# A change to a kernel

A Trainium2 kernel in Tile. Each change is traced through the code before it is run; then its result is given, and at the end why.

## The inputs

From the reference program:

~~~python
D_MODEL = 2048
BATCH = 1
SEQ = 256
DEPTH = 2
N_RET_HEADS = 8
RET_HEAD_DIM = 128
RET_WIDTH = N_RET_HEADS * RET_HEAD_DIM
N_MLA_HEADS = 8
MLA_NOPE_DIM = 128
MLA_ROPE_DIM = 64
MLA_QK_DIM = MLA_NOPE_DIM + MLA_ROPE_DIM
MLA_V_DIM = 128
MLA_Q_RANK = 512
MLA_KV_RANK = 512
MLA_WIDTH = N_MLA_HEADS * MLA_V_DIM
MIX_WIDTH_A = RET_WIDTH + MLA_WIDTH
SPLIT_A = (RET_WIDTH, 2 * RET_WIDTH, 3 * RET_WIDTH,
           3 * RET_WIDTH + MLA_Q_RANK,
           3 * RET_WIDTH + MLA_Q_RANK + MLA_KV_RANK,
           3 * RET_WIDTH + MLA_Q_RANK + MLA_KV_RANK + MLA_ROPE_DIM)
IN_WIDTH_A = SPLIT_A[-1] + MIX_WIDTH_A
CONV_WIDTH = D_MODEL
CONV_KERNEL = 31
IN_WIDTH_C = 3 * CONV_WIDTH
CHUNK = 128
Q_BLOCK = 128
ROPE_BASE = 10000.0
EPS = 1e-6
N_EVEN = (DEPTH + 1) // 2
N_ODD = DEPTH // 2
kernel_name = 'hybrid_retention_mla_conformer'
_drawn_inputs = setup_inputs
def setup_inputs(seed: int = 0) -> dict:
    key = jax.random.key(seed)
    ks = jax.random.split(key, 24)
    f32 = jnp.float32
    def nrm(k, shape, scale):
        return jax.random.normal(k, shape, f32) * scale
    def gain(k, shape):
        return 1.0 + 0.02 * jax.random.normal(k, shape, f32)
    x = jax.random.normal(ks[0], (BATCH, SEQ, D_MODEL), f32)
    offs = jax.random.randint(ks[1], (BATCH, 1), 0, 1024, dtype=jnp.int32)
    positions = offs + jnp.arange(SEQ, dtype=jnp.int32)[None, :]
    E, O = N_EVEN, N_ODD
    return {
        'x': x,
        'positions': positions,
        'a_norm_g': gain(ks[2], (E, D_MODEL)),
        'a_w_in': nrm(ks[3], (E, D_MODEL, IN_WIDTH_A), D_MODEL ** -0.5),
        'a_q_a_norm_g': gain(ks[4], (E, MLA_Q_RANK)),
        'a_w_q_b': nrm(ks[5], (E, MLA_Q_RANK, N_MLA_HEADS * MLA_QK_DIM), MLA_Q_RANK ** -0.5),
        'a_kv_a_norm_g': gain(ks[6], (E, MLA_KV_RANK)),
        'a_w_kv_b': nrm(ks[7], (E, MLA_KV_RANK, N_MLA_HEADS * (MLA_NOPE_DIM + MLA_V_DIM)), MLA_KV_RANK ** -0.5),
        'a_q_norm_g': gain(ks[8], (E, MLA_QK_DIM)),
        'a_k_norm_g': gain(ks[9], (E, MLA_QK_DIM)),
        'a_ret_norm_g': gain(ks[10], (E, RET_WIDTH)),
        'a_w_out': nrm(ks[11], (E, MIX_WIDTH_A, D_MODEL), MIX_WIDTH_A ** -0.5),
        'c_norm_g': gain(ks[12], (O, D_MODEL)),
        'c_w_in': nrm(ks[13], (O, D_MODEL, IN_WIDTH_C), D_MODEL ** -0.5),
        'c_conv_w': nrm(ks[14], (O, CONV_KERNEL, CONV_WIDTH), CONV_KERNEL ** -0.5),
        'c_conv_b': 0.02 * jax.random.normal(ks[15], (O, CONV_WIDTH), f32),
        'c_ln_g': gain(ks[16], (O, CONV_WIDTH)),
        'c_ln_b': 0.02 * jax.random.normal(ks[17], (O, CONV_WIDTH), f32),
        'c_w_out': nrm(ks[18], (O, CONV_WIDTH, D_MODEL), CONV_WIDTH ** -0.5),
    }
def setup_inputs(seed=0):
    import zlib
    import numpy as np
    out = dict(_drawn_inputs(seed))
    spreads = {}
    factors = {'a_norm_g': 3.225,
     'a_q_a_norm_g': 8.0,
     'a_kv_a_norm_g': 8.0,
     'a_q_norm_g': 8.0,
     'a_k_norm_g': 8.0,
     'a_ret_norm_g': 20.629,
     'c_norm_g': 6.096,
     'c_conv_b': 11.728,
     'c_ln_g': 26.868,
     'c_ln_b': 26.642}
    for name, (base, spread) in spreads.items():
        noise = np.random.default_rng([zlib.crc32(name.encode()), seed]).standard_normal(out[name].shape)
        drawn = base * np.exp(spread * noise) if base else spread * noise
        out[name] = __import__('jax').numpy.asarray(drawn.astype(out[name].dtype))
    for name, factor in factors.items():
        out[name] = (out[name] * factor).astype(out[name].dtype)
    return out
~~~

## The kernel

This version passes the check below. Parts that the changes do not touch are left out, as marked.

~~~python
from contextlib import ExitStack
import concourse.bass as bass
import concourse.bacc as bacc
import concourse.tile as tile
from concourse import mybir
F32 = mybir.dt.float32
F32R = mybir.dt.float32r
I32 = mybir.dt.int32
AF = mybir.ActivationFunctionType
ALU = mybir.AluOpType
AX = mybir.AxisListType
PSUM = bass.MemoryType.PSUM
P = 128
T = 256
D = 2048
KT = D // P
EPS = 1e-6
HEADS = 8
RKS = 4
NOPE = 128
ROPE = 64
QK = NOPE + ROPE
SCALE = QK ** -0.5
TAPS = 31
RVC = 272
TAP_RATE = 8
MAGIC = 12582912.0
TWO_PI = 6.283185307179586
C1 = 6.28125
C2 = 0.0019340515136718750
C3 = TWO_PI - C1 - C2
HALF_PI = 1.5707963267948966
PI_LO = 3.1415925
CA = dict(g=0, invp=16, sgn=17, inv=18)
CA_N = 18 + 32
CB = dict(qa=0, kva=4, ret=8, qn=16, kn=17, cg=18, cb=34, lg=50, lb=66, qr=82, kr=146, cw=210)
CB_1 = 210
CB_N = CB_1 + KT * TAPS
def body(ctx, tc, a):
    nc = tc.nc
    act = nc.scalar.activation
    V = nc.vector
    G = nc.gpsimd
    wpool = ctx.enter_context(tc.tile_pool(name="wpool", bufs=1))
    spool = ctx.enter_context(tc.tile_pool(name="spool", bufs=1))
    cpool = ctx.enter_context(tc.tile_pool(name="cpool", bufs=1))
    tpool = ctx.enter_context(tc.tile_pool(name="tpool", bufs=4))
    mpool = ctx.enter_context(tc.tile_pool(name="mpool", bufs=2))
    psm = ctx.enter_context(tc.tile_pool(name="psm", bufs=4, space=PSUM))
    psx = ctx.enter_context(tc.tile_pool(name="psx", bufs=4, space=PSUM))
    uid = [0]
    def nm(s):
        uid[0] += 1
        return f"{s}_{uid[0]}"
    def slot(i, dt=F32):
        return spool.tile([P, 2048], dt, tag=f"s{i}", name=nm(f"s{i}"))
    def tmp():
        return tpool.tile([P, 512], F32, tag="t", name=nm("t"))
    def small(n=16):
        return mpool.tile([P, n], F32, tag=f"m{n}", name=nm("m"), bufs=12)
    def mmps():
        return psm.tile([P, 512], F32, tag="mm", name=nm("mm"))
    def auxps():
        return psx.tile([P, 512], F32, tag="aux", name=nm("aux"))
    def ts(out, in0, s1, s2, op0, op1, eng=None):
        (eng or V).tensor_scalar(out=out, in0=in0, scalar1=s1, scalar2=s2, op0=op0, op1=op1)
    def tt(out, in0, in1, op, eng=None):
        (eng or V).tensor_tensor(out=out, in0=in0, in1=in1, op=op)
    def stt(out, in0, s, in1, op0, op1):
        V.scalar_tensor_tensor(out=out, in0=in0, scalar=s, in1=in1, op0=op0, op1=op1)
    def two(ap):
        return ap.rearrange("p (a t) -> p a t", a=2)
    def both(ap, n=2):
        return ap.unsqueeze(1).broadcast_to((ap.shape[0], n, ap.shape[1]))
    clock = [0]
    due = []
    def later(n, fn):
        due.append((clock[0] + n, len(due), fn))
    conv_on = [None]
    def tick():
        clock[0] += 1
        if conv_on[0]:
            conv_on[0]()
        while True:
            ready = [e for e in due if e[0] <= clock[0] and e[2] is not None]
            if not ready:
                return
            e = min(ready, key=lambda e: e[:2])
            due[e[1]] = (e[0], e[1], None)
            e[2]()
    def flush():
        while any(e[2] is not None for e in due):
            tick()
    class Stream:
        def __init__(self):
            self.units = []
            self.raw = {}
            self.hl = {}
            self.dma_n = 0
            self.prep_n = 0
        def add(self, ap, eng):
            self.units.append((ap, eng))
            return len(self.units) - 1
        def dma_to(self, u):
            while self.dma_n < min(u + 1, len(self.units)):
                i = self.dma_n
                ap = self.units[i][0]
                n = ap.shape[1]
                r = wpool.tile([P, n], F32, tag="raw", name=nm("raw"), bufs=3)
                nc.sync.dma_start(r[:, :], ap)
                self.raw[i] = r
                self.dma_n += 1
        def prep_to(self, j):
            while self.prep_n < min(j + 1, 2 * len(self.units)):
                i = self.prep_n
                u, h = divmod(i, 2)
                if h == 0:
                    self.dma_to(u + 2)
                ap, eng = self.units[u]
                n = ap.shape[1] // 2
                src = self.raw[u][:, h * n:(h + 1) * n]
                hi = wpool.tile([P, n], F32R, tag="whi", name=nm("whi"), bufs=5)
                lo = wpool.tile([P, n], F32R, tag="wlo", name=nm("wlo"), bufs=5)
                act(hi[:, :], src, AF.Copy)
                tt(lo[:, :], src, hi[:, :].bitcast(F32), ALU.subtract, eng)
                self.hl[i] = (hi, lo)
                self.prep_n += 1
        def half(self, u, h):
            j = 2 * u + h
            tick()
            self.prep_to(j + 4)
            return self.hl.pop(j)
    st = Stream()
    def mm3(ps, l, r, start, stop):
        (lh, ll), (rh, rl) = l, r
        mm = nc.tensor.matmul
        mm(ps, lh, rh, start=start, stop=False, skip_group_check=True)
        mm(ps, lh, rl, start=False, stop=False, skip_group_check=True)
        mm(ps, ll, rh, start=False, stop=stop, skip_group_check=True)
    def rs_chain(out, src, dim):
        n = out.shape[1]
        pn = out.shape[0]
        def t():
            return tmp()[:pn, :n] if n > 16 else small()[:pn, :n]
        v = t()
        ts(v, src, 1.0 / dim, EPS, ALU.mult, ALU.add)
        y = t()
        act(y, v, AF.Ln)
        act(y, y, AF.Exp, scale=-0.5)
        q = t()
        stt(q, y, -0.5, y, ALU.mult, ALU.mult)
        tt(q, q, v, ALU.mult)
        stt(out, q, 1.5, y, ALU.add, ALU.mult)
# ... lines 154 to 156 left out
    u_qk, u_b = {}, {}
    for h in range(HEADS):
        u_qk[h] = [st.add(a["w_in"][4 + 2 * h + i], V) for i in range(2)]
# ... lines 160 to 163 left out
    u_ab = [st.add(a["c_in"][i], G) for i in range(32)]
    u_cg = [st.add(a["c_in"][32 + i], G) for i in range(16)]
    u_co1 = [st.add(a["c_out1"][i], G) for i in range(8)]
    u_co2 = [st.add(a["c_out2"][i], G) for i in range(8)]
    ca = cpool.tile([P, CA_N], F32, name="ca")
    cb = cpool.tile([P, CB_N], F32, name="cb")
    ident = cpool.tile([P, P], F32, name="ident")
    amask = cpool.tile([P, T], F32, name="amask")
    ones = cpool.tile([P, P], F32, name="ones")
# ... lines 173 to 177 left out
    xl = [slot(4, F32R), slot(5, F32R)]
    def kk(tiles, k):
        return tiles[k // 8][:, (k % 8) * T:(k % 8 + 1) * T]
    for q in range(8):
# ... lines 182 to 187 left out
    def x_split(q):
        for k in range(2 * q, 2 * q + 2):
            g = ca[:, k:k + 1]
            act(kk(xh, k), kk(xr, k), AF.Copy, scale=g)
            stt(kk(xl, k), kk(xr, k), g, kk(xh, k).bitcast(F32), ALU.mult, ALU.subtract)
# ... lines 193 to 202 left out
    R = cpool.tile([P, T], F32, tag="R", name="R")
    e0 = cpool.tile([P, 1280], F32, tag="e", name="e0")
    Rt = cpool.tile([P, 2], F32, name="Rt")
    def token_cols(dst, acc, dim):
        ps = auxps()
        for t in range(2):
            nc.tensor.matmul(ps[:, t:t + 1], acc[:, t * P:(t + 1) * P], ones[:, 0:1], start=True, stop=True)
        rs_chain(dst, ps[:, 0:2], dim)
    def bcast_rs(dst, acc, dim):
        n = dst.shape[1]
        ps = auxps()
        nc.tensor.matmul(ps[:, :n], ones[:, :], acc, start=True, stop=True)
        rs_chain(dst, ps[:, :n], dim)
    def kgroup(units, ncols, nk, rhs, hook=None):
        banks = [mmps() for _ in range(ncols // 2)]
        total = len(units) * nk
        k = 0
        for u in units:
            for h in range(2):
                hi, lo = st.half(u, h)
                for i in range(nk // 2):
                    if hook:
                        hook(k)
                    for c in range(ncols):
                        o = (i * ncols + c) * P
                        mm3(banks[c // 2][:, (c % 2) * T:(c % 2 + 1) * T],
                            (hi[:, o:o + P], lo[:, o:o + P]), rhs(k),
                            k == 0 and c % 2 == 0, k == total - 1)
                    k += 1
        return banks
    def col(ps, u, rhs):
        for h in range(2):
            hi, lo = st.half(u, h)
            for i in range(8):
                k = h * 8 + i
                mm3(ps, (hi[:, i * P:(i + 1) * P], lo[:, i * P:(i + 1) * P]), rhs(k), k == 0, k == KT - 1)
    def pair(us, rhs):
        ps = mmps()
        for c in range(2):
            col(ps[:, c * T:(c + 1) * T], us[c], rhs)
        return ps
    def xrhs(k):
        return kk(xh, k), kk(xl, k)
    ch = slot(7, F32R)
    cl = slot(8, F32R)
    rc = cpool.tile([P, 4], F32, name="rc")
    cosR, sinR = e0[:, 0:T], e0[:, T:2 * T]
    rt = e0[:, 512:1024].rearrange("p (w t s d) -> p w t s d", w=2, t=2, s=2)
    krope = e0[:, 1024:1152].rearrange("p (t d) -> p t d", t=2)
    kbase = e0[:, 1152:1280].rearrange("p (t d) -> p t d", t=2)
    x_split(0)
    st.prep_to(1)
    x_split(1)
    def first_hook(k):
        if k % 2 == 0 and k // 2 + 2 < 8:
            x_split(k // 2 + 2)
    cq = kgroup(u_cq, 4, 2, xrhs, first_hook)
    craw = []
    def latent(banks, which):
        base = 1024 * which
        c = craw[0]
        for b in range(2):
            tt(two(c[:, base + 512 * b:base + 512 * b + 512]), two(banks[b][:, :]), both(R[:, :]), ALU.mult)
        s = tmp()
        s2 = tmp()
        act(s[:, :], c[:, base:base + 512], AF.Square)
        act(s2[:, :], c[:, base + 512:base + 1024], AF.Square)
        tt(s[:, :], s[:, :], s2[:, :], ALU.add)
        tt(s[:, 0:T], s[:, 0:T], s[:, T:512], ALU.add)
        later(3, lambda: token_cols(rc[:, 2 * which:2 * which + 2], s, 512))
# ... lines 273 to 277 left out
    def angles():
# ... lines 279 to 281 left out
        V.tensor_scalar(out=ang[:, 0:T], in0=posf[:, 0:T], scalar1=ca[:, CA["invp"]:CA["invp"] + 1], scalar2=None, op0=ALU.mult)
# ... lines 283 to 285 left out
        NA = T + 64
# ... lines 287 to 290 left out
        V.tensor_scalar(out=n_[:, NA:2 * NA], in0=n_[:, NA:2 * NA], scalar1=MAGIC, scalar2=None, op0=ALU.add)
        V.tensor_scalar(out=n_, in0=n_, scalar1=MAGIC, scalar2=None, op0=ALU.subtract)
# ... lines 293 to 296 left out
        V.tensor_scalar(out=red[:, NA:2 * NA], in0=red[:, NA:2 * NA], scalar1=HALF_PI, scalar2=None, op0=ALU.add)
# ... lines 298 to 301 left out
    def rope_tables(sin, cos):
        tt(cosR, cos[:, 0:T], R[:, :], ALU.mult)
        stt(sinR, sin[:, 0:T], ca[:, CA["sgn"]:CA["sgn"] + 1], R[:, :], ALU.mult, ALU.mult)
        for w in range(2):
            g = cb[:, CB["qr"] + 64 * w:CB["qr"] + 64 * w + 64]
            for t in range(2):
                c32, s32 = cos[:, T + 32 * t:T + 32 * t + 32], sin[:, T + 32 * t:T + 32 * t + 32]
                tt(two(rt[:, w, t, 0, :]), two(g), both(c32), ALU.mult)
                stt(rt[:, w, t, 1, 0:32], g[:, 32:64], -1.0, s32, ALU.mult, ALU.mult)
                tt(rt[:, w, t, 1, 32:64], g[:, 0:32], s32, ALU.mult)
    sincos = angles()
    def norm_x():
        bcast_rs(R[:, :], sq[:, 0:T], D)
        token_cols(Rt[:, :], sq, D)
        craw.append(slot(6))
        latent(cq, 0)
        rope_tables(*sincos)
# ... lines 319 to 325 left out
    for c in range(4):
        pst = [mmps(), mmps()]
        for uh in range(2):
            for h in range(2):
                hi, lo = st.half(u_rv[c][uh], h)
                for i in range(4):
# ... lines 332 to 334 left out
                    for t in range(2):
                        tk = slice(t * P, (t + 1) * P)
                        mm3(pst[t][:, :RVC], (rh[:, tk], rl[:, tk]), (hi[:, w], lo[:, w]), k == 0, k == KT - 1)
        for t in range(2):
            n = RVC if c < 3 else 208
            act(vret[:, t * 1024 + c * RVC:t * 1024 + c * RVC + n], pst[t][:, 0:n], AF.Copy, scale=Rt[:, t:t + 1])
            if c == 3:
                act(krope[:, t, :], pst[t][:, 208:272], AF.Copy, scale=Rt[:, t:t + 1])
    ksq = cpool.tile([P, 2], F32, name="ksq")
    for t in range(2):
        m = tmp()
        act(m[:, 128:192], krope[:, t, :], AF.Square, accum_out=ksq[:, t:t + 1])
        tt(m[:, 0:64], krope[:, t, :], rt[:, 1, t, 0, :], ALU.mult)
        tt(m[:, 64:96], krope[:, t, 32:64], rt[:, 1, t, 1, 0:32], ALU.mult)
        tt(m[:, 96:128], krope[:, t, 0:32], rt[:, 1, t, 1, 32:64], ALU.mult)
        tt(kbase[:, t, :], m[:, 0:64], m[:, 64:128], ALU.add)
    retn = slot(13)
    def ret_rope(ps):
        m1 = tmp()
        m2 = tmp()
        tt(two(m1[:, :]), two(ps[:, :]), both(cosR), ALU.mult)
        tt(two(m2[64:128, :]), two(ps[0:64, :]), both(sinR[0:64, :]), ALU.mult)
        tt(two(m2[0:64, :]), two(ps[64:128, :]), both(sinR[64:128, :]), ALU.mult)
        tt(m1[:, :], m1[:, :], m2[:, :], ALU.add)
        return m1
    def ret_scores(h, m1):
        sps = auxps()
        nc.tensor.matmul(sps[:, 0:T], m1[:, T:T + P], m1[:, 0:T], start=True, stop=True)
        nc.tensor.matmul(sps[:, T:T + P], m1[:, T + P:2 * T], m1[:, P:T], start=True, stop=True)
        s = tmp()
        tt(s[:, 0:T], sps[:, 0:T], dmask[:, h * T:(h + 1) * T], ALU.mult)
        tt(s[:, T:T + P], sps[:, T:T + P], dmask[:, h * T:h * T + P], ALU.mult)
        later(2, lambda: ret_out(h, s))
    rbank = [None]
    def ret_out(h, s):
        if h % 2 == 0:
            rbank[0] = auxps()
        rps = rbank[0]
        o = (h % 2) * T
        nc.tensor.matmul(rps[:, o:o + T], vret[:, h * P:(h + 1) * P], s[:, 0:T], start=True, stop=False)
        nc.tensor.matmul(rps[:, o + P:o + T], vret[:, 1024 + h * P:1024 + (h + 1) * P], s[:, T:T + P], start=False, stop=True)
        if h % 2 == 1:
            sqr = tmp()
            act(sqr[:, :], rps[:, :], AF.Square)
            later(1, lambda: ret_norm(h - 1, rps, sqr))
    def ret_norm(h0, rps, sqr):
        rr = tmp()
        bcast_rs(rr[:, :], sqr[:, :], P)
        for i in range(2):
            h = h0 + i
            stt(retn[:, h * T:(h + 1) * T], rps[:, i * T:(i + 1) * T], cb[:, CB["ret"] + h:CB["ret"] + h + 1],
                rr[:, i * T:(i + 1) * T], ALU.mult, ALU.mult)
    vm = slot(11)
    qkr = slot(12)
    qT = slot(14)
    kT = slot(1)
    rT = slot(6)
    def bproj(u, base):
        pst = [mmps(), mmps()]
        for h in range(2):
            hi, lo = st.half(u, h)
            for i in range(2):
                k = 2 * h + i
                w = slice(i * 512, (i + 1) * 512)
                for t in range(2):
                    sl = slice(base + k * T + t * P, base + k * T + (t + 1) * P)
                    mm3(pst[t][:, :], (ch[:, sl], cl[:, sl]), (hi[:, w], lo[:, w]), k == 0, k == 3)
        return pst
    def evac_tok(dst, off, pst, which):
        for t in range(2):
            o = t * 1024 + off if which != 2 else t * 512
            r = rc[:, 2 * (which == 1) + t:2 * (which == 1) + t + 1]
            act(dst[:, o:o + 512], pst[t][:, :], AF.Copy, scale=r)
    def head_norm(which, t, nope):
        n0 = nope[:, t * 1024:(t + 1) * 1024]
        ssum = small()
# ... lines 411 to 422 left out
        rs_chain(r[:, 0:8], ssum[:, 0:8], QK)
        def per_head(ap, n):
            return ap.unsqueeze(2).broadcast_to((P, 8, n))
        n3 = n0.rearrange("p (h d) -> p h d", h=8)
# ... lines 427 to 439 left out
        else:
            tt(o3, both(kbase[:, t, :], 8), per_head(r[:, 0:8], ROPE), ALU.mult)
    def transpose_nope(which, dst, nope, hp):
        ps = auxps()
        for i in range(2):
            for t in range(2):
                o = t * 1024 + (2 * hp + i) * P
                nc.tensor.transpose(ps[:, i * T + t * P:i * T + (t + 1) * P], nope[:, o:o + P], ident[:, :])
        act(dst[:, hp * 512:(hp + 1) * 512], ps[:, :], AF.Copy, scale=cb[:, CB["qn"] + which:CB["qn"] + which + 1])
    def transpose_rope(which, pp):
        ps = auxps()
        for i in range(2):
            for t in range(2):
                o = 1024 * which + t * 512 + (2 * pp + i) * P
                nc.tensor.transpose(ps[:, i * T + t * P:i * T + (t + 1) * P], qkr[:, o:o + P], ident[:, :])
        act(rT[:, 1024 * which + pp * 512:1024 * which + (pp + 1) * 512], ps[:, :], AF.Copy)
    def heads_to_features(which, dst, nope, lag):
        for t in range(2):
            head_norm(which, t, nope)
        for hp in range(4):
            later(lag + hp // 2, lambda hp=hp: transpose_nope(which, dst, nope, hp))
        for pp in range(2):
            later(lag + 2, lambda pp=pp: transpose_rope(which, pp))
    nope = slot(0)
    for h in range(HEADS):
        m1 = ret_rope(pair(u_qk[h], xrhs))
        later(2, lambda h=h, m1=m1: ret_scores(h, m1))
        if h < 3:
            pst = bproj(u_b[h], 0)
            if h < 2:
                evac_tok(nope, h * 512, pst, 0)
            else:
                evac_tok(qkr, 0, pst, 2)
                heads_to_features(0, qT, nope, 5)
        elif h < 7:
            pst = bproj(u_b[h], 1024)
            if h < 5:
                evac_tok(vm, (h - 3) * 512, pst, 1)
            else:
                if h == 5:
                    nope = slot(0)
                evac_tok(nope, (h - 5) * 512, pst, 1)
                if h == 6:
                    heads_to_features(1, kT, nope, 4)
    att = slot(7)
    asl = []
    def att_scores(h):
        sps = auxps()
        rb = (h % 2) * 64
        ro = (h // 2) * T
        qn = qT[:, h * T:(h + 1) * T]
        kn = kT[:, h * T:(h + 1) * T]
        qr = rT[rb:rb + 64, ro:ro + T]
        kr = rT[rb:rb + 64, 1024 + ro:1024 + ro + T]
        mm = nc.tensor.matmul
        mm(sps[:, 0:P], qn[:, 0:P], kn[:, 0:P], start=True, stop=False)
        mm(sps[:, 0:P], qr[:, 0:P], kr[:, 0:P], start=False, stop=True)
        mm(sps[:, P:384], qn[:, P:T], kn, start=True, stop=False)
        mm(sps[:, P:384], qr[:, P:T], kr, start=False, stop=True)
        s = asl[0][:, (h % 3) * 384:(h % 3 + 1) * 384]
        mx = small()
        cols = [(0, P), (P, 384)]
        for t in range(2):
            c0, c1 = cols[t]
            V.tensor_tensor_reduce(out=s[:, c0:c1], in0=sps[:, c0:c1], in1=amask[:, T - (c1 - c0):T], scale=1.0, scalar=-3.0e38,
                                   op0=ALU.add, op1=ALU.max, accum_out=mx[:, t:t + 1])
        V.tensor_scalar(out=mx[:, 2:4], in0=mx[:, 0:2], scalar1=-SCALE, scalar2=None, op0=ALU.mult)
        for t in range(2):
            c0, c1 = cols[t]
            act(s[:, c0:c1], s[:, c0:c1], AF.Exp, bias=mx[:, 2 + t:3 + t], scale=SCALE, accum_out=mx[:, 4 + t:5 + t])
        V.reciprocal(mx[:, 6:8], mx[:, 4:6])
        for t in range(2):
            c0, c1 = cols[t]
            V.tensor_scalar(out=s[:, c0:c1], in0=s[:, c0:c1], scalar1=mx[:, 6 + t:7 + t], scalar2=None, op0=ALU.mult)
        later(3, lambda: att_transpose(h, s))
    def att_transpose(h, s):
        pt = auxps()
        for i in range(3):
            nc.tensor.transpose(pt[:, i * P:(i + 1) * P], s[:, i * P:(i + 1) * P], ident[:, :])
        pT = asl[0][:, 1152 + (h % 2) * 384:1152 + (h % 2 + 1) * 384]
        act(pT, pt[:, 0:384], AF.Copy)
        later(1, lambda: att_out(h, pT))
    def att_out(h, pT):
        ops = auxps()
        nc.tensor.matmul(ops[:, 0:T], vm[:, h * P:(h + 1) * P], pT[:, 0:T], start=True, stop=False)
        nc.tensor.matmul(ops[:, P:T], vm[:, 1024 + h * P:1024 + (h + 1) * P], pT[:, T:384], start=False, stop=True)
        act(att[:, h * T:(h + 1) * T], ops[:, 0:T], AF.Copy)
    def att_start():
        asl.append(slot(10))
        for h in range(HEADS):
            later(2 * h, lambda h=h: att_scores(h))
        later(2 * HEADS + 3, att_end)
    gt = [slot(0), slot(8)]
    mh, ml, x1 = [], [], []
    ready = [0, False]
    def att_end():
        mh.extend([slot(9, F32R), slot(10, F32R)])
        ml.extend([slot(12, F32R), slot(1, F32R)])
        x1.extend([slot(14), slot(11)])
        for i in range(2):
            G.dma_start(x1[i][:, :], a["x"][:, i * 2048:(i + 1) * 2048])
        nc.scalar.preload_act_table_set("silu_and_others")
        ready[1] = True
        mix_to(ready[0])
    mixed = [0]
    def mix_to(n):
        while mixed[0] < n:
            j = mixed[0]
            mixed[0] += 1
            src = retn if j < 4 else att
            o = (j % 4) * 512
            m = tmp()
            g = gt[j // 4][:, o:o + 512]
            act(g, g, AF.Silu)
            tt(m[:, :], src[:, o:o + 512], g, ALU.mult)
            act(mh[j // 4][:, o:o + 512], m[:, :], AF.Copy)
            tt(ml[j // 4][:, o:o + 512], m[:, :], mh[j // 4][:, o:o + 512].bitcast(F32), ALU.subtract)
    later(5, att_start)
    for j in range(8):
        ps = pair(u_gate[2 * j:2 * j + 2], xrhs)
        o = (j % 4) * 512
        tt(two(gt[j // 4][:, o:o + 512]), two(ps[:, :]), both(R[:, :]), ALU.mult)
        ready[0] = j + 1
        if ready[1]:
            mix_to(j + 1)
    flush()
    mix_to(8)
    def mrhs(k):
        return kk(mh, k), kk(ml, k)
    yh = [slot(2, F32R), slot(3, F32R)]
    yl = [slot(4, F32R), slot(5, F32R)]
    nh = [slot(6, F32R), slot(7, F32R)]
    nl = []
    e1 = cpool.tile([P, 1280], F32, tag="e", name="e1")
    acc = e1[:, 0:512]
    R1 = cpool.tile([P, T], F32, tag="R", name="R1")
    def cg(k):
        return cb[:, CB["cg"] + k:CB["cg"] + k + 1]
    for j in range(8):
        ps = pair(u_out[2 * j:2 * j + 2], mrhs)
        o = (j % 4) * 512
        xs = x1[j // 4][:, o:o + 512]
        tt(xs, ps[:, :], xs, ALU.add)
        for i in range(2):
            k = 2 * j + i
            act(kk(yh, k), kk(x1, k), AF.Copy, scale=cg(k))
            stt(kk(yl, k), kk(x1, k), cg(k), kk(yh, k).bitcast(F32), ALU.mult, ALU.subtract)
        if j == 0:
            act(acc, xs, AF.Square)
        else:
            m = tmp()
            act(m[:, :], xs, AF.Square)
            tt(acc, acc, m[:, :], ALU.add)
    tt(acc[:, 0:T], acc[:, 0:T], acc[:, T:512], ALU.add)
    def norm_x1():
        bcast_rs(R1[:, :], acc[:, 0:T], D)
        nl.extend([slot(12, F32R), slot(1, F32R)])
        for j in range(8):
            o = (j % 4) * 512
            m = tmp()
            tt(two(m[:, :]), two(x1[j // 4][:, o:o + 512]), both(R1[:, :]), ALU.mult)
            for i in range(2):
                k = 2 * j + i
                mk = m[:, i * T:(i + 1) * T]
                act(kk(nh, k), mk, AF.Copy, scale=cg(k))
                stt(kk(nl, k), mk, cg(k), kk(nh, k).bitcast(F32), ALU.mult, ALU.subtract)
    def yrhs(k):
        return kk(yh, k), kk(yl, k)
    def nrhs(k):
        return kk(nh, k), kk(nl, k)
    UP = TAPS - 1 + T
    upt = [slot(13), slot(9), slot(10)]
    def upad(c, lo, n):
        o = (c % 7) * UP + lo
        return upt[c // 7][:, o:o + n]
    for c in range(16):
        G.memset(upad(c, 0, TAPS - 1), 0.0)
    dd = [slot(0), slot(8)]
    ops_q = []
    def conv_ops(c, ps, o):
        d = ps[:, o:o + T]
        w = CB["cw"] + c * TAPS
        def init():
            act(d, upad(c, TAPS - 1, T), AF.Identity, bias=cb[:, CB["cb"] + c:CB["cb"] + c + 1],
                scale=cb[:, w + TAPS - 1:w + TAPS])
        def tap(i):
            return lambda: stt(d, upad(c, i, T), cb[:, w + i:w + i + 1], d, ALU.mult, ALU.add)
        return [init] + [tap(i) for i in range(TAPS - 1)]
    K = e1[:, 1024:1280]
    s1 = e1[:, 0:512]
    s2 = e1[:, 512:1024]
    def ds(q):
        return dd[q // 4][:, (q % 4) * 512:(q % 4) * 512 + 512]
    def centre(q, src):
        tt(two(ds(q)), two(src), both(K), ALU.subtract)
        if q == 0:
            V.tensor_copy(s1, ds(q))
            act(s2, ds(q), AF.Square)
        else:
            m = tmp()
            act(m[:, :], ds(q), AF.Square)
            tt(s1, s1, ds(q), ALU.add)
            tt(s2, s2, m[:, :], ALU.add)
    def shift():
        m = tmp()
        tt(m[:, :], ds(0), ds(1), ALU.add)
        tt(m[:, 0:T], m[:, 0:T], m[:, T:512], ALU.add)
        def f():
            kps = auxps()
            nc.tensor.matmul(kps[:, 0:T], ones[:, :], m[:, 0:T], start=True, stop=True)
            V.tensor_scalar(out=K, in0=kps[:, 0:T], scalar1=1.0 / 512, scalar2=None, op0=ALU.mult)
            centre(0, ds(0))
            centre(1, ds(1))
        later(2, f)
    def conv_fin(p, ps):
        def f():
            if p < 2:
                act(ds(p), ps[:, :], AF.Copy)
                if p == 1:
                    shift()
            else:
                centre(p, ps[:, :])
        return f
    def drain(n):
        for _ in range(min(n, len(ops_q))):
            ops_q.pop(0)()
    later(1, norm_x1)
    conv_on[0] = lambda: drain(TAP_RATE)
    for c in range(16):
        ps = pair(u_ab[2 * c:2 * c + 2], yrhs if c < 1 else nrhs)
        sg = tmp()
        if c < 1:
            tt(two(sg[:, :]), two(ps[:, :]), both(R1[:, :]), ALU.mult)
            act(sg[:, T:512], sg[:, T:512], AF.Sigmoid)
            tt(upad(c, TAPS - 1, T), sg[:, 0:T], sg[:, T:512], ALU.mult)
        else:
            act(sg[:, 0:T], ps[:, T:512], AF.Sigmoid)
            tt(upad(c, TAPS - 1, T), ps[:, 0:T], sg[:, 0:T], ALU.mult)
        if c % 2 == 1:
            cps = auxps()
            for z in zip(conv_ops(c - 1, cps, 0), conv_ops(c, cps, T)):
                ops_q.extend(z)
            ops_q.append(conv_fin(c // 2, cps))
    cgt = [slot(2), slot(3)]
    for j in range(8):
        ps = pair(u_cg[2 * j:2 * j + 2], nrhs)
        o = (j % 4) * 512
        act(cgt[j // 4][:, o:o + 512], ps[:, :], AF.Silu)
    conv_on[0] = None
    drain(len(ops_q))
    flush()
    tt(s1[:, 0:T], s1[:, 0:T], s1[:, T:512], ALU.add)
    tt(s2[:, 0:T], s2[:, 0:T], s2[:, T:512], ALU.add)
    lps = auxps()
    nc.tensor.matmul(lps[:, 0:T], ones[:, :], s1[:, 0:T], start=True, stop=True)
    nc.tensor.matmul(lps[:, T:512], ones[:, :], s2[:, 0:T], start=True, stop=True)
    mu = tmp()
    V.tensor_scalar(out=mu[:, 0:T], in0=lps[:, 0:T], scalar1=1.0 / D, scalar2=None, op0=ALU.mult)
    m = tmp()
    tt(m[:, 0:T], mu[:, 0:T], mu[:, 0:T], ALU.mult)
    stt(m[:, 0:T], m[:, 0:T], -float(D), lps[:, T:512], ALU.mult, ALU.add)
    ls = cpool.tile([P, T], F32, tag="R", name="ls")
    rs_chain(ls[:, :], m[:, 0:T], D)
    zh = [slot(4, F32R), slot(5, F32R)]
    zl = [slot(9, F32R), slot(10, F32R)]
    for j in range(8):
        o = (j % 4) * 512
        d = ds(j)
        tt(two(d), two(d), both(mu[:, 0:T]), ALU.subtract)
        tt(two(d), two(d), both(ls[:, :]), ALU.mult)
        for i in range(2):
            k = 2 * j + i
            act(kk(dd, k), kk(dd, k), AF.Silu, bias=cb[:, CB["lb"] + k:CB["lb"] + k + 1],
                scale=cb[:, CB["lg"] + k:CB["lg"] + k + 1])
        tt(d, d, cgt[j // 4][:, o:o + 512], ALU.mult)
        act(zh[j // 4][:, o:o + 512], d, AF.Copy)
        tt(zl[j // 4][:, o:o + 512], d, zh[j // 4][:, o:o + 512].bitcast(F32), ALU.subtract)
    def zrhs(k):
        return kk(zh, k), kk(zl, k)
    def store(j, ps, n):
        for i in range(n):
            w = 512 // n
            o = (j % 4) * 512 + i * w
            xs = x1[j // 4][:, o:o + w]
            tt(xs, ps[:, i * w:(i + 1) * w], xs, ALU.add)
            nc.sync.dma_start(a["out"][:, j * 512 + i * w:j * 512 + (i + 1) * w], xs)
    banks = kgroup(u_co1, 8, 2, zrhs)
    for j in range(4):
        store(j, banks[j], 1)
    for j in range(4):
        ps = mmps()
        for c in range(2):
            col(ps[:, c * T:(c + 1) * T], u_co2[2 * j + c], zrhs)
            o = j * 512 + c * T
            xs = x1[1][:, o:o + T]
            tt(xs, ps[:, c * T:(c + 1) * T], xs, ALU.add)
            nc.sync.dma_start(a["out"][:, 2048 + o:2048 + o + T], xs)
def layout(i):
    import numpy as np
    f = np.float32
    A = lambda n: np.asarray(i[n])
    o = {}
    def feat(v):
        return v.reshape(-1, P).T
    def colt(w):
        k, n = w.shape
        return np.ascontiguousarray(w.reshape(k // P, P, n // P, P).transpose(2, 1, 0, 3)).reshape(n // P, P, -1)
    def kmaj(w, nk):
        k, n = w.shape
        return np.ascontiguousarray(w.reshape(k // P // nk, nk, P, n).transpose(0, 2, 1, 3)).reshape(k // P // nk, P, nk * n)
    def chunks(w, c):
        k, n = w.shape
        return np.ascontiguousarray(w.reshape(k // P, P, n // c, c).transpose(2, 1, 0, 3))
# ... lines 753 to 776 left out
    def inv(d):
        e = -np.arange(0, d, 2, dtype=f) / f(d)
        return np.power(10000.0, e.astype(np.float64)).astype(f)
    def rows(v):
        return np.broadcast_to(v[None, :], (P, v.shape[0]))
# ... lines 782 to 784 left out
    qn, kn = A("a_q_norm_g")[0], A("a_k_norm_g")[0]
# ... lines 786 to 792 left out
    lg = np.log1p(-(2.0 ** (-5.0 - np.arange(HEADS))))
# ... lines 794 to 797 left out
def kernel(**inputs):
# ... lines 799 to 804 left out
    for name, v in arrays.items():
        t = nc.dram_tensor(f"in_{name}", v.shape, mybir.dt.from_np(v.dtype), kind="ExternalInput").ap()
        feeds[f"in_{name}"] = v
        aps[name] = t
    aps["out"] = nc.dram_tensor("out0", (P, KT * T), F32, kind="ExternalOutput").ap()
    with tile.TileContext(nc) as tc:
        with ExitStack() as ctx:
            ctx.enter_context(tc.manual_schedule(engines={mybir.EngineType.PE}))
            body(ctx, tc, aps)
    r = run_bass_kernel_spmd(nc, [feeds], core_ids=[0])
    y = np.asarray(r.results[0]["out0"]).reshape(P, KT, T)
    return np.ascontiguousarray(y.transpose(2, 1, 0)).reshape(1, T, D)
~~~

## The check

Each version is built for the chip and then run in the instruction-level simulator with its race detector on. The run must end, and the outputs must be finite and agree with the reference within bounds. A version can fail by a data race, a semaphore race, a deadlock, NaN or inf, wrong values, a read of memory that it has not written, or a refusal by the build. The simulator fills memory that was never written with NaN and refuses most reads of bytes that still belong to an earlier tile. Tile gives a tile its slot at its first write; tiles of one tag take their slots in the order in which the code first writes them, while other ready work may be reordered; a deadlock over slots is found when the kernel is built. The race detector takes semaphore waits and drains, with what follows from them, as order. Queue order serves between TensorE's matmuls and transposes, except in the row-tile case below; on another engine it does not order a compute instruction's write after an earlier compute instruction's read, whatever the distance. It also counts as data races, when nothing orders them, two engines on one PSUM bank and 32-partition quadrant, reads included; two matmuls from different row tiles of one tiling mode into one bank and quadrant; and two Pool instructions in which different Q7 cores both read or both write the same 16 partitions, the cores being counted from each operand's start partition. A wait on an engine's compute instruction covers its earlier compute instructions. Most reads of SBUF or PSUM bytes last written under another tensor's name are refused, padding included.

## Change 1, to the kernel above

~~~diff
--- before.py
+++ after.py
@@ -23,7 +23,8 @@
 SCALE = QK ** -0.5
 TAPS = 31
 RVC = 272
-TAP_RATE = 8
+TAP_RATE = 6.4
+ENG = {mybir.EngineType.PE, mybir.EngineType.Activation, mybir.EngineType.DVE}
 MAGIC = 12582912.0
 TWO_PI = 6.283185307179586
 C1 = 6.28125
@@ -44,7 +45,7 @@
     wpool = ctx.enter_context(tc.tile_pool(name="wpool", bufs=1))
     spool = ctx.enter_context(tc.tile_pool(name="spool", bufs=1))
     cpool = ctx.enter_context(tc.tile_pool(name="cpool", bufs=1))
-    tpool = ctx.enter_context(tc.tile_pool(name="tpool", bufs=4))
+    tpool = ctx.enter_context(tc.tile_pool(name="tpool", bufs=6))
     mpool = ctx.enter_context(tc.tile_pool(name="mpool", bufs=2))
     psm = ctx.enter_context(tc.tile_pool(name="psm", bufs=4, space=PSUM))
     psx = ctx.enter_context(tc.tile_pool(name="psx", bufs=4, space=PSUM))
@@ -95,9 +96,9 @@
         def __init__(self):
             self.units = []
             self.raw = {}
-            self.hl = {}
-            self.dma_n = 0
-            self.prep_n = 0
+            self.hi = {}
+            self.lo = {}
+            self.dma_n = self.hi_n = self.lo_n = 0
         def add(self, ap, eng):
             self.units.append((ap, eng))
             return len(self.units) - 1
@@ -110,26 +111,33 @@
                 nc.sync.dma_start(r[:, :], ap)
                 self.raw[i] = r
                 self.dma_n += 1
-        def prep_to(self, j):
-            while self.prep_n < min(j + 1, 2 * len(self.units)):
-                i = self.prep_n
-                u, h = divmod(i, 2)
+        def part(self, i):
+            u, h = divmod(i, 2)
+            n = self.units[u][0].shape[1] // 2
+            return u, h, n
+        def hi_to(self, j):
+            while self.hi_n < min(j + 1, 2 * len(self.units)):
+                u, h, n = self.part(self.hi_n)
                 if h == 0:
                     self.dma_to(u + 2)
-                ap, eng = self.units[u]
-                n = ap.shape[1] // 2
-                src = self.raw[u][:, h * n:(h + 1) * n]
                 hi = wpool.tile([P, n], F32R, tag="whi", name=nm("whi"), bufs=5)
-                lo = wpool.tile([P, n], F32R, tag="wlo", name=nm("wlo"), bufs=5)
-                act(hi[:, :], src, AF.Copy)
-                tt(lo[:, :], src, hi[:, :].bitcast(F32), ALU.subtract, eng)
-                self.hl[i] = (hi, lo)
-                self.prep_n += 1
+                act(hi[:, :], self.raw[u][:, h * n:(h + 1) * n], AF.Copy)
+                self.hi[self.hi_n] = hi
+                self.hi_n += 1
+        def lo_to(self, j):
+            while self.lo_n < min(j + 1, 2 * len(self.units)):
+                u, h, n = self.part(self.lo_n)
+                lo = wpool.tile([P, n], F32R, tag="wlo", name=nm("wlo"), bufs=4)
+                tt(lo[:, :], self.raw[u][:, h * n:(h + 1) * n], self.hi[self.lo_n][:, :].bitcast(F32),
+                   ALU.subtract, self.units[u][1])
+                self.lo[self.lo_n] = lo
+                self.lo_n += 1
         def half(self, u, h):
             j = 2 * u + h
             tick()
-            self.prep_to(j + 4)
-            return self.hl.pop(j)
+            self.lo_to(j + 3)
+            self.hi_to(j + 4)
+            return self.hi[j], self.lo[j]
     st = Stream()
     def mm3(ps, l, r, start, stop):
         (lh, ll), (rh, rl) = l, r
@@ -251,8 +259,11 @@
     krope = e0[:, 1024:1152].rearrange("p (t d) -> p t d", t=2)
     kbase = e0[:, 1152:1280].rearrange("p (t d) -> p t d", t=2)
     x_split(0)
-    st.prep_to(1)
+    st.hi_to(1)
+    st.lo_to(1)
     x_split(1)
+    st.hi_to(3)
+    st.lo_to(2)
     def first_hook(k):
         if k % 2 == 0 and k // 2 + 2 < 8:
             x_split(k // 2 + 2)
@@ -349,19 +360,20 @@
         tt(m[:, 96:128], krope[:, t, 0:32], rt[:, 1, t, 1, 32:64], ALU.mult)
         tt(kbase[:, t, :], m[:, 0:64], m[:, 64:128], ALU.add)
     retn = slot(13)
-    def ret_rope(ps):
-        m1 = tmp()
+    ring = slot(1)
+    def ret_rope(h, ps):
+        m1 = ring[:, (h % 2) * 512:(h % 2) * 512 + 512]
         m2 = tmp()
-        tt(two(m1[:, :]), two(ps[:, :]), both(cosR), ALU.mult)
+        tt(two(m1), two(ps[:, :]), both(cosR), ALU.mult)
         tt(two(m2[64:128, :]), two(ps[0:64, :]), both(sinR[0:64, :]), ALU.mult)
         tt(two(m2[0:64, :]), two(ps[64:128, :]), both(sinR[64:128, :]), ALU.mult)
-        tt(m1[:, :], m1[:, :], m2[:, :], ALU.add)
+        tt(m1, m1, m2[:, :], ALU.add)
         return m1
     def ret_scores(h, m1):
         sps = auxps()
         nc.tensor.matmul(sps[:, 0:T], m1[:, T:T + P], m1[:, 0:T], start=True, stop=True)
         nc.tensor.matmul(sps[:, T:T + P], m1[:, T + P:2 * T], m1[:, P:T], start=True, stop=True)
-        s = tmp()
+        s = ring[:, 1024 + (h % 2) * 512:1024 + (h % 2) * 512 + 384]
         tt(s[:, 0:T], sps[:, 0:T], dmask[:, h * T:(h + 1) * T], ALU.mult)
         tt(s[:, T:T + P], sps[:, T:T + P], dmask[:, h * T:h * T + P], ALU.mult)
         later(2, lambda: ret_out(h, s))
@@ -387,7 +399,7 @@
     vm = slot(11)
     qkr = slot(12)
     qT = slot(14)
-    kT = slot(1)
+    kT = []
     rT = slot(6)
     def bproj(u, base):
         pst = [mmps(), mmps()]
@@ -462,8 +474,8 @@
             later(lag + 2, lambda pp=pp: transpose_rope(which, pp))
     nope = slot(0)
     for h in range(HEADS):
-        m1 = ret_rope(pair(u_qk[h], xrhs))
-        later(2, lambda h=h, m1=m1: ret_scores(h, m1))
+        m1 = ret_rope(h, pair(u_qk[h], xrhs))
+        later(4, lambda h=h, m1=m1: ret_scores(h, m1))
         if h < 3:
             pst = bproj(u_b[h], 0)
             if h < 2:
@@ -480,15 +492,16 @@
                     nope = slot(0)
                 evac_tok(nope, (h - 5) * 512, pst, 1)
                 if h == 6:
-                    heads_to_features(1, kT, nope, 4)
-    att = slot(7)
+                    kT.append(slot(7))
+                    heads_to_features(1, kT[0], nope, 5)
+    att = []
     asl = []
     def att_scores(h):
         sps = auxps()
         rb = (h % 2) * 64
         ro = (h // 2) * T
         qn = qT[:, h * T:(h + 1) * T]
-        kn = kT[:, h * T:(h + 1) * T]
+        kn = kT[0][:, h * T:(h + 1) * T]
         qr = rT[rb:rb + 64, ro:ro + T]
         kr = rT[rb:rb + 64, 1024 + ro:1024 + ro + T]
         mm = nc.tensor.matmul
@@ -507,11 +520,13 @@
         for t in range(2):
             c0, c1 = cols[t]
             act(s[:, c0:c1], s[:, c0:c1], AF.Exp, bias=mx[:, 2 + t:3 + t], scale=SCALE, accum_out=mx[:, 4 + t:5 + t])
+        later(1, lambda: att_scale(h, s, mx, cols))
+    def att_scale(h, s, mx, cols):
         V.reciprocal(mx[:, 6:8], mx[:, 4:6])
         for t in range(2):
             c0, c1 = cols[t]
             V.tensor_scalar(out=s[:, c0:c1], in0=s[:, c0:c1], scalar1=mx[:, 6 + t:7 + t], scalar2=None, op0=ALU.mult)
-        later(3, lambda: att_transpose(h, s))
+        later(2, lambda: att_transpose(h, s))
     def att_transpose(h, s):
         pt = auxps()
         for i in range(3):
@@ -523,7 +538,9 @@
         ops = auxps()
         nc.tensor.matmul(ops[:, 0:T], vm[:, h * P:(h + 1) * P], pT[:, 0:T], start=True, stop=False)
         nc.tensor.matmul(ops[:, P:T], vm[:, 1024 + h * P:1024 + (h + 1) * P], pT[:, T:384], start=False, stop=True)
-        act(att[:, h * T:(h + 1) * T], ops[:, 0:T], AF.Copy)
+        if h == 0:
+            att.append(slot(1))
+        act(att[0][:, h * T:(h + 1) * T], ops[:, 0:T], AF.Copy)
     def att_start():
         asl.append(slot(10))
         for h in range(HEADS):
@@ -534,7 +551,7 @@
     ready = [0, False]
     def att_end():
         mh.extend([slot(9, F32R), slot(10, F32R)])
-        ml.extend([slot(12, F32R), slot(1, F32R)])
+        ml.extend([slot(12, F32R), slot(7, F32R)])
         x1.extend([slot(14), slot(11)])
         for i in range(2):
             G.dma_start(x1[i][:, :], a["x"][:, i * 2048:(i + 1) * 2048])
@@ -546,7 +563,7 @@
         while mixed[0] < n:
             j = mixed[0]
             mixed[0] += 1
-            src = retn if j < 4 else att
+            src = retn if j < 4 else att[0]
             o = (j % 4) * 512
             m = tmp()
             g = gt[j // 4][:, o:o + 512]
@@ -554,7 +571,7 @@
             tt(m[:, :], src[:, o:o + 512], g, ALU.mult)
             act(mh[j // 4][:, o:o + 512], m[:, :], AF.Copy)
             tt(ml[j // 4][:, o:o + 512], m[:, :], mh[j // 4][:, o:o + 512].bitcast(F32), ALU.subtract)
-    later(5, att_start)
+    later(7, att_start)
     for j in range(8):
         ps = pair(u_gate[2 * j:2 * j + 2], xrhs)
         o = (j % 4) * 512
@@ -568,7 +585,7 @@
         return kk(mh, k), kk(ml, k)
     yh = [slot(2, F32R), slot(3, F32R)]
     yl = [slot(4, F32R), slot(5, F32R)]
-    nh = [slot(6, F32R), slot(7, F32R)]
+    nh = [slot(6, F32R), slot(1, F32R)]
     nl = []
     e1 = cpool.tile([P, 1280], F32, tag="e", name="e1")
     acc = e1[:, 0:512]
@@ -593,7 +610,7 @@
     tt(acc[:, 0:T], acc[:, 0:T], acc[:, T:512], ALU.add)
     def norm_x1():
         bcast_rs(R1[:, :], acc[:, 0:T], D)
-        nl.extend([slot(12, F32R), slot(1, F32R)])
+        nl.extend([slot(12, F32R), slot(7, F32R)])
         for j in range(8):
             o = (j % 4) * 512
             m = tmp()
@@ -651,6 +668,39 @@
             centre(0, ds(0))
             centre(1, ds(1))
         later(2, f)
+    zh, zl = [], []
+    def norm_sums():
+        tt(s1[:, 0:T], s1[:, 0:T], s1[:, T:512], ALU.add)
+        tt(s2[:, 0:T], s2[:, 0:T], s2[:, T:512], ALU.add)
+        later(2, norm_conv)
+    def norm_conv():
+        lps = auxps()
+        nc.tensor.matmul(lps[:, 0:T], ones[:, :], s1[:, 0:T], start=True, stop=True)
+        nc.tensor.matmul(lps[:, T:512], ones[:, :], s2[:, 0:T], start=True, stop=True)
+        mu = tmp()
+        V.tensor_scalar(out=mu[:, 0:T], in0=lps[:, 0:T], scalar1=1.0 / D, scalar2=None, op0=ALU.mult)
+        m = tmp()
+        tt(m[:, 0:T], mu[:, 0:T], mu[:, 0:T], ALU.mult)
+        stt(m[:, 0:T], m[:, 0:T], -float(D), lps[:, T:512], ALU.mult, ALU.add)
+        ls = cpool.tile([P, T], F32, tag="R", name="ls")
+        rs_chain(ls[:, :], m[:, 0:T], D)
+        zh.extend([slot(4, F32R), slot(5, F32R)])
+        zl.extend([slot(9, F32R), slot(10, F32R)])
+        for j in range(8):
+            later(j // 2, lambda j=j: z_pair(j, mu, ls))
+    def z_pair(j, mu, ls):
+        if True:
+            o = (j % 4) * 512
+            d = ds(j)
+            tt(two(d), two(d), both(mu[:, 0:T]), ALU.subtract)
+            tt(two(d), two(d), both(ls[:, :]), ALU.mult)
+            for i in range(2):
+                k = 2 * j + i
+                act(kk(dd, k), kk(dd, k), AF.Silu, bias=cb[:, CB["lb"] + k:CB["lb"] + k + 1],
+                    scale=cb[:, CB["lg"] + k:CB["lg"] + k + 1])
+            tt(d, d, cgt[j // 4][:, o:o + 512], ALU.mult)
+            act(zh[j // 4][:, o:o + 512], d, AF.Copy)
+            tt(zl[j // 4][:, o:o + 512], d, zh[j // 4][:, o:o + 512].bitcast(F32), ALU.subtract)
     def conv_fin(p, ps):
         def f():
             if p < 2:
@@ -659,27 +709,45 @@
                     shift()
             else:
                 centre(p, ps[:, :])
+                if p == 7:
+                    later(0, norm_sums)
         return f
     def drain(n):
         for _ in range(min(n, len(ops_q))):
             ops_q.pop(0)()
-    later(1, norm_x1)
-    conv_on[0] = lambda: drain(TAP_RATE)
-    for c in range(16):
-        ps = pair(u_ab[2 * c:2 * c + 2], yrhs if c < 1 else nrhs)
+    def glu_late(c, ps):
         sg = tmp()
-        if c < 1:
-            tt(two(sg[:, :]), two(ps[:, :]), both(R1[:, :]), ALU.mult)
-            act(sg[:, T:512], sg[:, T:512], AF.Sigmoid)
-            tt(upad(c, TAPS - 1, T), sg[:, 0:T], sg[:, T:512], ALU.mult)
-        else:
-            act(sg[:, 0:T], ps[:, T:512], AF.Sigmoid)
+        tt(two(sg[:, :]), two(ps[:, :]), both(R1[:, :]), ALU.mult)
+        act(sg[:, T:512], sg[:, T:512], AF.Sigmoid)
+        tt(upad(c, TAPS - 1, T), sg[:, 0:T], sg[:, T:512], ALU.mult)
+        conv_add(c)
+    def glu(c, ps):
+        sg = tmp()
+        act(sg[:, 0:T], ps[:, T:512], AF.Sigmoid)
+        def f():
             tt(upad(c, TAPS - 1, T), ps[:, 0:T], sg[:, 0:T], ALU.mult)
+            conv_add(c)
+        later(1, f)
+    def conv_add(c):
         if c % 2 == 1:
             cps = auxps()
             for z in zip(conv_ops(c - 1, cps, 0), conv_ops(c, cps, T)):
                 ops_q.extend(z)
             ops_q.append(conv_fin(c // 2, cps))
+    later(2, norm_x1)
+    owed = [0.0]
+    def pace():
+        owed[0] = owed[0] + TAP_RATE if ops_q else 0.0
+        n = int(owed[0])
+        owed[0] -= n
+        drain(n)
+    conv_on[0] = pace
+    for c in range(16):
+        ps = pair(u_ab[2 * c:2 * c + 2], yrhs if c < 2 else nrhs)
+        if c < 2:
+            later(2, lambda c=c, ps=ps: glu_late(c, ps))
+        else:
+            glu(c, ps)
     cgt = [slot(2), slot(3)]
     for j in range(8):
         ps = pair(u_cg[2 * j:2 * j + 2], nrhs)
@@ -688,32 +756,6 @@
     conv_on[0] = None
     drain(len(ops_q))
     flush()
-    tt(s1[:, 0:T], s1[:, 0:T], s1[:, T:512], ALU.add)
-    tt(s2[:, 0:T], s2[:, 0:T], s2[:, T:512], ALU.add)
-    lps = auxps()
-    nc.tensor.matmul(lps[:, 0:T], ones[:, :], s1[:, 0:T], start=True, stop=True)
-    nc.tensor.matmul(lps[:, T:512], ones[:, :], s2[:, 0:T], start=True, stop=True)
-    mu = tmp()
-    V.tensor_scalar(out=mu[:, 0:T], in0=lps[:, 0:T], scalar1=1.0 / D, scalar2=None, op0=ALU.mult)
-    m = tmp()
-    tt(m[:, 0:T], mu[:, 0:T], mu[:, 0:T], ALU.mult)
-    stt(m[:, 0:T], m[:, 0:T], -float(D), lps[:, T:512], ALU.mult, ALU.add)
-    ls = cpool.tile([P, T], F32, tag="R", name="ls")
-    rs_chain(ls[:, :], m[:, 0:T], D)
-    zh = [slot(4, F32R), slot(5, F32R)]
-    zl = [slot(9, F32R), slot(10, F32R)]
-    for j in range(8):
-        o = (j % 4) * 512
-        d = ds(j)
-        tt(two(d), two(d), both(mu[:, 0:T]), ALU.subtract)
-        tt(two(d), two(d), both(ls[:, :]), ALU.mult)
-        for i in range(2):
-            k = 2 * j + i
-            act(kk(dd, k), kk(dd, k), AF.Silu, bias=cb[:, CB["lb"] + k:CB["lb"] + k + 1],
-                scale=cb[:, CB["lg"] + k:CB["lg"] + k + 1])
-        tt(d, d, cgt[j // 4][:, o:o + 512], ALU.mult)
-        act(zh[j // 4][:, o:o + 512], d, AF.Copy)
-        tt(zl[j // 4][:, o:o + 512], d, zh[j // 4][:, o:o + 512].bitcast(F32), ALU.subtract)
     def zrhs(k):
         return kk(zh, k), kk(zl, k)
     def store(j, ps, n):
@@ -726,14 +768,12 @@
     banks = kgroup(u_co1, 8, 2, zrhs)
     for j in range(4):
         store(j, banks[j], 1)
-    for j in range(4):
+    for c in range(8):
         ps = mmps()
-        for c in range(2):
-            col(ps[:, c * T:(c + 1) * T], u_co2[2 * j + c], zrhs)
-            o = j * 512 + c * T
-            xs = x1[1][:, o:o + T]
-            tt(xs, ps[:, c * T:(c + 1) * T], xs, ALU.add)
-            nc.sync.dma_start(a["out"][:, 2048 + o:2048 + o + T], xs)
+        col(ps[:, 0:T], u_co2[c], zrhs)
+        xs = x1[1][:, c * T:(c + 1) * T]
+        tt(xs, ps[:, 0:T], xs, ALU.add)
+        nc.sync.dma_start(a["out"][:, 2048 + c * T:2048 + (c + 1) * T], xs)
 def layout(i):
     import numpy as np
     f = np.float32
@@ -809,7 +849,7 @@
     aps["out"] = nc.dram_tensor("out0", (P, KT * T), F32, kind="ExternalOutput").ap()
     with tile.TileContext(nc) as tc:
         with ExitStack() as ctx:
-            ctx.enter_context(tc.manual_schedule(engines={mybir.EngineType.PE}))
+            ctx.enter_context(tc.manual_schedule(engines=ENG))
             body(ctx, tc, aps)
     r = run_bass_kernel_spmd(nc, [feeds], core_ids=[0])
     y = np.asarray(r.results[0]["out0"]).reshape(P, KT, T)
~~~

### Trace

**1. The diff, hunk by hunk.**
- `TAP_RATE` goes from 8 to 6.4, and `ENG` names PE, Activation and DVE for `manual_schedule`.
- `tpool` goes from 4 to 6 buffers of 2048 B.
- `Stream`: `prep_to` is split into `hi_to` and `lo_to`; tag `wlo` goes from 5 to 4 buffers; `half` calls `lo_to(j + 3)` and then `hi_to(j + 4)`.
- The start of the stream is primed to hi 3 and lo 2.
- Retention: `m1` and `s` move from `tmp()` to `ring = slot(1)`, and the lag of `ret_scores` goes from 2 to 4.
- `kT` moves to slot 7 and `att` to slot 1. `ml[1]` and `nl[1]` move to slot 7, `nh[1]` to slot 1.
- `att_scale` is split off, and the lag of `att_start` goes from 5 to 7.
- The tail norm becomes `norm_sums`, `norm_conv` and `z_pair`, all scheduled on ticks.
- GLU is deferred (`glu_late`, `glu`), `norm_x1` goes to lag 2, and `pace` replaces the fixed drain.
- The last projection takes one bank per column tile.

**2. Stream rings.** Does raw u+2 reuse a slot whose reader comes later? `dma_to(u + 2)` runs when hi 2u is made, in `half` j = 2u-4. `lo_to(j + 3)` has already issued lo 2u-1, the last reader of raw u-1. At priming, hi 2 calls `dma_to(3)` after lo 0 and lo 1. In the first `half`, lo 3 is issued, then hi 4 calls `dma_to(4)`, which replaces raw 1. For `whi`, hi j+4 replaces hi j-1, whose matmuls and lo are behind it. For `wlo` with four buffers, lo j+3 replaces lo j-1. `lo_to(j + 3)` needs hi j+3, made by the previous call. All of it closes in program order.

**3. Space.** `tpool` adds 4096 B. A `wlo` buffer is as large as its largest tile: the `u_rv` halves carry 4 × 272 floats, 4352 B, so dropping one pays for the addition. The slot tags stay the same.

**4. Retention ring.** Does `m1` of h+2 overwrite `m1` of h too early? An iteration is 4 ticks for the pair and 2 for `bproj`, so the rewrite comes 12 ticks later, while `ret_scores` reads at +4. The `s` half is written at +4, read at +6 and rewritten at +16. Both are distinct halves of 512 columns inside 2048, and the cross-engine waits are Tile's.

**5. Slots 7 and 1.** Let t0 be the clock after `bproj` of h=6, the last read of `ch`. `kT` is written by the transposes at t0+5 and t0+6, and rope follows at t0+7. Pair 7 ends at t0+4, so `ret_scores(7)` runs at t0+8, `ret_out(7)` at t0+10 and `att_start` at t0+11. `att_out(0)` runs at t0+15, when `att` takes slot 1 with every ring reader issued. `gt[0]` takes slot 0 after t0+8, past the last read of `nope` at t0+6.

**6. Attention.** `att_scores(7)` is at t0+25, `att_scale` at +26, the transpose at +28 and `att_out(7)` at +29. `att_end` is at t0+30. The score buffer for h is rewritten 6 ticks later and transposed after 3. `ml[1]` in slot 7 follows the last `kT` read at t0+25. `att[0]` exists before `mix_to` reads it.

**7. Ordered engines and rings.** Can in-order ACT and DVE deadlock over `tmp` or PSUM? Holders across ticks are few: `sqr` for one tick, `sg` for one, the `m` of `shift` for two, `mu` for three. That stays within six. In the conv phase at most about three `mm` banks live at once. `cps` is first written by its `init`, and the queue finishes one `cps` before the next. No printed wait points forward in program order.

**8. Start of the conv phase.** Let the clock be 0 after the `u_out` loop. `norm_x1` runs at tick 2 and writes R1. Pair c occupies ticks 4c+1 to 4c+4. `glu_late(0)` is at 6 and `glu_late(1)` at 10. Pairs 0 and 1 use `yrhs`, and `nrhs` starts at c=2, after nh and nl exist. Those operands close.

**9. When does the queue empty?** Each `conv_ops` returns 1 + 30 = 31 operations, so a pair adds 62 plus the `conv_fin`, 63. Eight pairs give 504. `conv_add(1)` runs at tick 10, and since `tick` calls `conv_on` before the due list, the first drain is at tick 11. Does it starve? `conv_add(3)` arrives at tick 17, with 44 of 63 drained; `conv_add(5)` at tick 25, with 96 of 126. Supply of 63 per 8 ticks exceeds 6.4 per tick, so it does not. The last, `conv_add(15)`, is at tick 65. After 78 drains about 499 are out, and after 79 the limit of 505 covers all 504. The 79th drain is tick 89.

**10. Tail norm against the gate loop.** At tick 89 `conv_fin(7)` runs `centre(7, ...)` and `later(0, norm_sums)`, which fires in the same tick. `norm_conv` is due at 91, and `later(j // 2, ...)` puts `z_pair` 0,1 at 91; 2,3 at 92; 4,5 at 93; 6,7 at 94.

The question is whether `cgt` is written by then. Pair j of the `u_cg` loop takes ticks 65+4j to 68+4j, and `act(cgt[j // 4][:, o:o + 512], ps[:, :], AF.Silu)` comes after its last tick.
- j=5 is written after tick 88, before `z_pair(5)` at 93.
- j=6 is written after tick 92, before `z_pair(6)` at 94.
- j=7 takes ticks 93 to 96 and is written after tick 96, while `z_pair(7)` is emitted at tick 94.

**11. What z_pair(7) reads.** `tt(d, d, cgt[j // 4][:, o:o + 512], ALU.mult)` with j=7 reads `cgt[1][:, 1536:2048]`. `cgt[1]` got slot 3 at its first write, for j=4, but columns 1536 to 2047 have no write under that name yet. The slot's bytes there were last written as `yh[1]`. Tile derives dependencies from code order, so the later ACT write is only a write after this read and cannot feed it. No reordering rescues it. The old code ran this multiplication after the `u_cg` loop and `flush()`.

**12. Remaining places.** `zh` in slots 4 and 5 follows `yl`, last read in pair 1. `zl` in slots 9 and 10 follows the last tap at tick 89. `ls` in tag `R` follows `glu_late(1)`. The final loop uses half of each bank with its own start, writes disjoint `x1` columns, and covers 8 × 256 columns.

**13. Forecast.** Steps 2 to 8 and 12 close. Steps 9 to 11 give a read certain on every schedule: the last quarter of `cgt[1]` is read two ticks before its producer's pair ends. The expected first failure is a refused read of bytes still holding `yh[1]`. What remains uncertain is the tick count, which rests wholly on printed loops.

Verdict before the run: it reads memory that it has not written, or goes out of bounds (chance of passing: 4 in 100).

### Result

The version read memory that it had not written, or went out of bounds.

~~~text
RuntimeError: Attempt to read data for sbuf tensor s3_861_7415 (id: 747) accessed memory that's potentially conflicting with
  - s3_536_4027 (line 57, 
~~~

## Trying a fix

Steps 10 and 11 found it: the message's s3_861_7415 is `cgt[1]`, and s3_536_4027, another tile of that tag, is `yh[1]`; the text is cut after line 57. The repair must emit `z_pair(7)` after tick 96; `later(j, ...)` delays only the consumers.

~~~diff
--- before.py
+++ after.py
@@ -688,5 +688,5 @@
         zl.extend([slot(9, F32R), slot(10, F32R)])
         for j in range(8):
-            later(j // 2, lambda j=j: z_pair(j, mu, ls))
+            later(j, lambda j=j: z_pair(j, mu, ls))
     def z_pair(j, mu, ls):
         if True:
~~~

From `norm_conv` at tick 91, `z_pair(j)` now comes at 91+j: 4, 5, 6 and 7 at 95 to 98, while their gates are written after 84, 88, 92 and 96. `flush()` supplies ticks 97 and 98 before `kgroup`. `mu` lives longer, but only four further `tmp` tiles follow it, within six, and no space is added. The remaining risk is a fault in the last projections, which the refusal may have hidden. Chance of passing: 88 in 100.

The patched version passed the check.

The pass confirms that postponing the `z_pair` calls closes the refused read; it does not measure the ticks, and the patched version was not run on a chip. The lines left out may make earlier tiles of tag `s3`, so `yh[1]` need not be the only other one; it is the last one written before `cgt[1]`, since no line of `body` is left out between the two. It cures the fault, but also delays `z_pair(1)` to `z_pair(6)`, already in order. Entry 6 now falls in `flush()` and no longer inside the gate loop; entry 7, as long as it is called on a tick, had to leave that loop, because its gate is written there after the loop's last tick. `later(5, norm_conv)` with the old `j // 2` would put `z_pair(7)` at 97.

## Why change 1 failed

The deciding rule is the check's: most reads of SBUF or PSUM bytes last written under another tensor's name are refused. Tile does not make a read wait for a write that the code issues later. The original kernel had the same multiplication, protected by its place after the whole gate loop and `flush()`. By the code's order a chip would multiply by stale values and give wrong output (not run).

The trace in hindsight. The forecast was right. Step 10 decided it, with the counts of step 9 beneath it; step 11 named the operand. The list of holders in step 7 is incomplete: the `s` of `latent` is also held, for three ticks, by `later(3, ...)`. Step 3 rests on left-out lines for the width of the `u_rv` units. The two runs agree with the tick count without measuring it. The patched version keeps the rings, slots and lags of steps 2 to 8, which its simulator pass supports.

To carry over. When work is moved from after a loop onto a tick schedule inside it, compute the tick of each consumer's last index and compare it with the tick after which the loop writes that same index; the early indices can all be in order while the last one is not.
